# A change to a kernel

A Trainium2 kernel in Tile for eight cores. Each change is traced through the code before it is run; then its result is given, and at the end why.

## The inputs

From the reference program:

~~~python
D_MODEL = 2048
BATCH = 1
SEQ = 256
DEPTH = 1
HEAD_DIM = 64
Q_BLOCK = 128
A_GROUPS = ((128, 1), (512, 4), (2048, 16))
A_HEADS_PER_GROUP = 4
A_HEADS = A_HEADS_PER_GROUP * len(A_GROUPS)
B_HEADS = 8
B_KV_HEADS = 2
B_WINDOW = 128
C_HEADS = 12
C_KV_HEADS = 2
CMP_BLOCK = 32
CMP_STRIDE = 16
CMP_HIDDEN = 256
SLC_BLOCK = 64
SLC_TOPK = 16
C_WINDOW = 512
N_BRANCHES = 3
D_FF = 5632
RMS_EPS = 1e-6
NEG_INF = -1e30
A_OUT = A_HEADS_PER_GROUP * HEAD_DIM
B_OUT = B_HEADS * HEAD_DIM
C_OUT = C_HEADS * HEAD_DIM
A_QKV_COLS = 3 * A_HEADS * HEAD_DIM
B_Q_COLS = B_HEADS * HEAD_DIM
B_KV_COLS = 2 * B_KV_HEADS * HEAD_DIM
C_Q_COLS = C_HEADS * HEAD_DIM
C_KV_COLS = 6 * C_KV_HEADS * HEAD_DIM
C_GATE_COLS = 3 * C_HEADS
GATE_COLS = N_BRANCHES * D_MODEL
IN_COLS = A_QKV_COLS + B_Q_COLS + B_KV_COLS + C_Q_COLS + C_KV_COLS + C_GATE_COLS + GATE_COLS
kernel_name = 'hybrid_dilated_sink_nsa_macaron'
_drawn_inputs = setup_float32
def setup_float32(seed: int = 0) -> dict:
    key = jax.random.key(0)
    ks = jax.random.split(key, 18)
    f32 = jnp.float32
    def dense(k, shape, fan_in):
        return jax.random.normal(k, shape, f32) * (fan_in ** -0.5)
    def gain(k, shape):
        return 1.0 + 0.05 * jax.random.normal(k, shape, f32)
    return {
        'x': jax.random.normal(ks[0], (BATCH, SEQ, D_MODEL), f32),
        'ffn1_norm': gain(ks[1], (DEPTH, D_MODEL)),
        'ffn1_w_gu': dense(ks[2], (DEPTH, D_MODEL, 2 * D_FF), D_MODEL),
        'ffn1_w_down': dense(ks[3], (DEPTH, D_FF, D_MODEL), D_FF),
        'mix_norm': gain(ks[4], (DEPTH, D_MODEL)),
        'w_in': dense(ks[5], (DEPTH, D_MODEL, IN_COLS), D_MODEL),
        'qk_gain': gain(ks[6], (DEPTH, 3, 2, HEAD_DIM)),
        'sinks': 0.5 * jax.random.normal(ks[7], (DEPTH, B_HEADS), f32),
        'cmp_pos': 0.02 * jax.random.normal(ks[8], (DEPTH, 2, CMP_BLOCK, HEAD_DIM), f32),
        'cmp_w1': dense(ks[9], (DEPTH, 2, CMP_BLOCK * HEAD_DIM, CMP_HIDDEN), CMP_BLOCK * HEAD_DIM),
        'cmp_w2': dense(ks[10], (DEPTH, 2, CMP_HIDDEN, HEAD_DIM), CMP_HIDDEN),
        'w_branch_a': dense(ks[11], (DEPTH, A_OUT, D_MODEL), A_OUT),
        'w_branch_b': dense(ks[12], (DEPTH, B_OUT, D_MODEL), B_OUT),
        'w_branch_c': dense(ks[13], (DEPTH, C_OUT, D_MODEL), C_OUT),
        'w_out': dense(ks[14], (DEPTH, D_MODEL, D_MODEL), D_MODEL),
        'ffn2_norm': gain(ks[15], (DEPTH, D_MODEL)),
        'ffn2_w_gu': dense(ks[16], (DEPTH, D_MODEL, 2 * D_FF), D_MODEL),
        'ffn2_w_down': dense(ks[17], (DEPTH, D_FF, D_MODEL), D_FF),
    }
def setup_float32(seed=0):
    import zlib
    import numpy as np
    out = dict(_drawn_inputs(seed))
    spreads = {}
    factors = {'qk_gain': 3.224, 'sinks': 33.146, 'cmp_pos': 8.0, 'ffn2_norm': 2.906}
    for name, (base, spread) in spreads.items():
        noise = np.random.default_rng([zlib.crc32(name.encode()), seed]).standard_normal(out[name].shape)
        drawn = base * np.exp(spread * noise) if base else spread * noise
        out[name] = __import__('jax').numpy.asarray(drawn.astype(out[name].dtype))
    for name, factor in factors.items():
        out[name] = (out[name] * factor).astype(out[name].dtype)
    return out
def setup_inputs():
    return {k: jnp.asarray(v).astype(jnp.bfloat16) for k, v in setup_float32(0).items()}
~~~

## The kernel

This version passes the check below. Parts that the changes do not touch are left out, as marked.

~~~python
import numpy as np
from concourse import bass, mybir
BF = mybir.dt.bfloat16
F32 = mybir.dt.float32
AF = mybir.ActivationFunctionType
OP = mybir.AluOpType
AX = mybir.AxisListType
RG = [list(range(8))]
ALL = ("core_a", "core_b", "hbm")
EPS = 1e-6
NEG = -1e30
def input_shard_spec():
# ... lines 13 to 21 left out
def _tables():
# ... lines 23 to 40 left out
    tok = np.concatenate([relc, valid], 1).reshape(2, 128, 17)
# ... lines 42 to 84 left out
    fl = np.zeros((8, 128, 10), np.float32)
# ... lines 86 to 95 left out
    ident = np.eye(128, dtype=np.float32)
# ... lines 97 to 100 left out
def kernel(tc, ins, outs):
# ... lines 102 to 114 left out
    pid = nc.partition_id()
    pair = pid // 2
    hq = pid % 2
    grp = pid // 4
    out = outs[0]
    V, S, T, G, Y = nc.vector, nc.scalar, nc.tensor, nc.gpsimd, nc.sync
    ds = bass.ds
    E = mybir.EngineType
    def after(dma, ins_):
        tc.add_manual_dep(
            dma.ins,
            ins_.ins.name,
            mybir.DependencyInfo(mybir.DependencyClass.Sync, mybir.DependencyReason.DATA),
            reason="pace of the loads",
        )
# ... lines 130 to 136 left out
    ):
        def acc():
            return accp.tile([128, 2, 256], F32, name="acc", tag="acc")
        def aux(shape=(128, 512), dt=F32):
            return auxp.tile(list(shape), dt, name="aux", tag="aux")
# ... lines 142 to 147 left out
        S.dma_start(out=idb[:], in_=d_id[:, :])
        S.dma_start(out=gall[:], in_=ins["ffn1_norm"][0].rearrange("(k p) -> k p", p=128))
        for q in range(4):
            Y.dma_start(out=x_sb[:, :, q * 512 : (q + 1) * 512], in_=x_d[:, :, q * 512 : (q + 1) * 512])
        S.preload_act_table_set("silu_and_others")
        ident, blk = idb[:, 0:128], idb[:, 128:256]
        def load_gu(name, wgu):
            w = ins[name][0].rearrange("(k p) n -> p k n", p=128)
            for kc in range(8):
                ks = slice(2 * kc, 2 * kc + 2)
                if kc % 4 == 0:
                    k8 = slice(2 * kc, 2 * kc + 8)
                    Y.dma_start(out=wgu[:, k8, 704:768], in_=w[:, k8, ds(pid * 704 + (5632 + 640), 64)])
                Y.dma_start(out=wgu[:, ks, 0:704], in_=w[:, ks, ds(pid * 704, 704)])
                Y.dma_start(out=wgu[:, ks, 768:1408], in_=w[:, ks, ds(pid * 704 + 5632, 640)])
# ... lines 163 to 165 left out
        for s in range(2):
            cs = slice(1024 * s, 1024 * s + 1024)
            wdd = ins["ffn1_w_down"][0]
            Y.dma_start(out=wd1[:, 0:3, cs], in_=wdd[0:384, cs].rearrange("(k p) n -> p k n", p=128))
            Y.dma_start(out=wd1[:, 3:5, cs], in_=wdd[384:640, cs].rearrange("(k p) n -> p k n", p=128))
            Y.dma_start(out=wd1[0:64, 5, cs], in_=wdd[640:704, cs])
        win = ins["w_in"][0].rearrange("(k p) n -> p k n", p=128)
        wqg = sb.tile([128, 16, 1380], BF, name="wqg", tag="R2")
        wq = wqg[:, :, 0:612]
        wg = wqg[:, :, 612:1380].rearrange("p k (b n) -> p k b n", b=3)
# ... lines 176 to 183 stand in the diff
        gmix = sb.tile([128, 2, 2], BF, name="gmix")
        for s in range(2):
            G.dma_start(out=xs_sb[:, :, s, :], in_=x_d[:, :, ds(pid * 128 + 1024 * s, 128)])
            for i, n in enumerate(("mix_norm", "ffn2_norm")):
                G.dma_start(out=gmix[:, i, s : s + 1], in_=ins[n][0:1, ds(pid * 128 + 1024 * s, 128)].rearrange("a p -> p a"))
        fl = sb.tile([128, 10], F32, name="fl")
        G.dma_start(out=fl[:], in_=d_fl[ds(pid, 1), :, :].rearrange("a p f -> (a p) f"))
        oh = sb.tile([14, 5], BF, name="oh")
        G.dma_start(out=oh[:], in_=d_oneh[ds(pid, 1), :, :].rearrange("a p f -> (a p) f"))
        gb = sb.tile([14, 128], BF, name="gb")
        G.dma_start(out=gb[:], in_=d_gb[:, :])
        qkg = ins["qk_gain"][0].rearrange("a b d -> (a b) d")
        G.dma_start(out=gb[0:6, 0:64], in_=qkg)
        G.dma_start(out=gb[7:13, 64:128], in_=qkg)
        maskt = sb.tile([128, 5, 256], BF, name="maskt")
        G.dma_start(out=maskt[:], in_=d_mask[ds(hq, 1), :, :].rearrange("a p f -> (a p) f"))
        tok = sb.tile([128, 17], F32, name="tok")
        G.dma_start(out=tok[:], in_=d_tok[ds(hq, 1), :, :].rearrange("a p f -> (a p) f"))
        sl = sb.tile([128, 3], F32, name="sl")
        G.dma_start(out=sl[:], in_=d_sl[ds(pair, 1), :, :].rearrange("a p f -> (a p) f"))
        rows = sb.tile([1, 72], BF, name="rows")
        G.dma_start(out=rows[0:1, 0:64], in_=qkg[5:6, :])
        G.dma_start(out=rows[0:1, 64:72], in_=ins["sinks"][:, :])
        posr = sb.tile([32, 128], BF, name="posr")
        G.dma_start(out=posr[:], in_=ins["cmp_pos"][0].rearrange("v (j t) d -> (v j) (t d)", t=2))
        cw2 = sb.tile([128, 2, 2, 64], BF, name="cw2")
        G.dma_start(out=cw2[:], in_=ins["cmp_w2"][0].rearrange("v (h p) d -> p v h d", p=128))
# ... lines 211 to 218 left out
        hident = sb.tile([128, 128], BF, name="hident")
# ... lines 220 to 258 left out
        def gate_up(rhs, ss, rname, wgu, name, ksplit, mid=None):
            hid = sb.tile([128, 6, 256], BF, name=name + "_hid", tag="hid")
# ... lines 261 to 292 left out
        KB = (5, 0, 1, 2, 3, 4)
        def kn(kb):
            return 128 if kb < 5 else 64
        def evac(dst, src, i):
            if i % 2 == 0:
                return V.tensor_copy(dst, src)
            return S.activation(dst, src, AF.Copy)
        hid = gate_up(lambda n: xg[:, n, :], ss1[:], "r1", wgu1, "f1", 12)
# ... lines 301 to 308 left out
        ys = [sb.tile([128, 8, 256], BF, name=f"f1_y{s}", tag=f"y{s}") for s in range(2)]
# ... lines 310 to 313 left out
        def dn_pair(s, r):
            a = acc()
            for q in range(2):
                dn(a, q, 8 * s + r + q, KB, q == 0, q == 1)
            return evac(ys[s][:, r : r + 2, :], a[:], r // 2)
        a0, a1 = acc(), acc()
# ... lines 320 to 328 left out
        def reduce8(z, width=256):
            a = aux((128, 256))
            for r in range(8):
                T.matmul(a[:], lhsT=hident[:], rhs=z[:, r, :], start=(r == 0), stop=(r == 7))
            return a
        def send_x(xs, gidx, s, es, nm, sqs, ps):
            snd = sb.tile([128, 128 + 2 * s], F32, name=f"{nm}_s{s}", tag=f"s{s}")
            S.activation(snd[:, 0:128].bitcast(BF), xs, AF.Copy, scale=g2[:, gidx, s : s + 1])
            sq = wk.tile([128, 256], BF, name="sq", tag="sq")
            V.tensor_tensor(sq[:], xs, xs, op=OP.mult)
            sqs.append(sq)
            if s == 1:
                for h in range(2):
                    T.matmul(ps[:, h : h + 1], lhsT=sqs[0][:, h * 128 : (h + 1) * 128], rhs=onesb[:, 0:1], start=True, stop=False)
                    T.matmul(ps[:, h : h + 1], lhsT=sqs[1][:, h * 128 : (h + 1) * 128], rhs=onesb[:, 0:1], start=False, stop=True)
# ... lines 344 to 346 left out
            return [sb.tile([128, 8, 128 + 2 * s], F32, name=f"{nm}_e{s}", tag=f"e{s}") for s in range(2)]
        def rhs_of(es):
            return lambda n: es[n // 8][:, n % 8, 0:128].bitcast(BF)
        def stats_of(es, nm):
            ss = sb.tile([128, 2], F32, name=nm + "_ss")
            i = V.tensor_reduce(ss[:], es[1][:, :, 128:130].rearrange("p r h -> p h r"), axis=AX.X, op=OP.add)
            return ss, i
        zs = [sb.tile([128, 8, 256], BF, name=f"f1_z{s}", tag=f"z{s}") for s in range(2)]
# ... lines 355 to 361 stand in the diff
        def qblk(b):
            return acq[b // 2][:, b % 2, :]
        def qmm(b, n):
            M = 128 if b < 4 else 100
            T.matmul(qblk(b)[0:M], lhsT=wq[:, n, b * 128 : b * 128 + M], rhs=rhs(n), start=(n == 0 and b % 2 == 0), stop=(n == 15 and (b % 2 == 1 or b == 4)))
        with tc.collective(replica_groups=RG, shared_outs=[zs[0][:], zs[1][:], es[0][:], es[1][:]], sems=4) as cc:
            n_ = cc.remote_dma_broadcast_einops(zs[0][:], ys[0][:], remote_sem=cc.sems[0], rearrange=A2A)
            cc.wait_inc(cc.sems[0], n_, acquire=[zs[0][:]])
            ev = dn_pair(1, 0)
            for kc in range(4, 8):
                d = load_wq(kc)
                if kc == 4:
                    after(d, ev)
            Y.dma_start(out=wq[:, :, 576:612], in_=win[:, :, 4608:4644])
            dn_pair(1, 2)
            dn_pair(1, 4)
            a = reduce8(zs[0])
            V.scalar_tensor_tensor(x1[:, 0, :], a[:], 1.0, xres[:, 0, :], op0=OP.mult, op1=OP.add)
            sqs = []
# ... lines 381 to 387 stand in the diff
                for b in range(5):
                    qmm(b, n)
            a = reduce8(zs[1])
            ps = aux((128, 2))
            V.scalar_tensor_tensor(x1[:, 1, :], a[:], 1.0, xres[:, 1, :], op0=OP.mult, op1=OP.add)
            for b in range(5):
                qmm(b, 4)
            snd = send_x(x1[:, 1, :], 0, 1, es, "m", sqs, ps)
            n_ = cc.remote_dma_broadcast_einops(es[1][:], snd[:], remote_sem=cc.sems[3], repeat=AG)
            cc.wait_inc(cc.sems[3], n_, acquire=[es[1][:]])
            for n in range(5, 8):
                for b in range(5):
                    qmm(b, n)
# ... lines 401 to 416 stand in the diff
        V.tensor_copy(gn[:], pg[:])
        cgt = sb.tile([128, 256], F32, name="cgt")
        E2 = ov.tile([68, 72, 256], BF, name="E2", offset=0)
        Y.dma_start(out=E2[64:68], in_=d_aug[:, :, :])
        for n in range(8, 12):
            for b in range(5):
# ... lines 423 to 430 stand in the diff
                sq = wk.tile([128, 256], BF, name="sqq", tag="sq")
                S.activation(sq[0:M], q[0:M], AF.Square)
# ... lines 433 to 451 stand in the diff
            def gmm(i, n):
                dblk, b = i // 3, i % 3
                T.matmul(gblk(i), lhsT=wg[:, n, b, dblk * 128 : (dblk + 1) * 128], rhs=rhs(n), start=(n == 0 and i % 2 == 0), stop=(n == 15 and i % 2 == 1))
# ... lines 455 to 483 stand in the diff
        cgl = sb.tile([128, 128], F32, name="cgl")
        V.tensor_copy(cgl[64:100], cgt[64:100, ds(hq * 128, 128)])
        T.transpose(pgt[:], cgl[64:100, :], identf[64:100, 64:100])
        cth = sb.tile([128, 36], F32, name="cth")
        S.activation(cth[:], pgt[:], AF.Tanh, scale=0.5)
        cg = sb.tile([128, 9], F32, name="cg")
        V.tensor_scalar(cg[:], cth[:, ds(pair * 9, 9)], 0.5, 0.5, op0=OP.mult, op1=OP.add)
        prow = aux((128, 72))
        T.matmul(prow[:], lhsT=one1[:], rhs=rows[:], start=True, stop=True)
        kgb = sb.tile([128, 72], F32, name="kgb")
        V.tensor_copy(kgb[:], prow[:])
        sink = sb.tile([128, 2], F32, name="sink")
        V.tensor_copy(sink[:], kgb[:, ds(pair * 2 + 64, 2)])
        nsink = sb.tile([128, 2], F32, name="nsink")
        V.tensor_scalar(nsink[:], sink[:], -1.0, None, op0=OP.mult)
        bcmp = sb.tile([128, 3, 15], F32, name="bcmp")
        for j in range(3):
            V.tensor_scalar(bcmp[:, j, :], tok[:, 0:15], sl[:, j : j + 1], None, op0=OP.mult)
        T3 = sb.tile([128, 2, 16, 16], BF, name="T3")
        ppos = aux((128, 32), BF)
        T.transpose(ppos[:], posr[:], ident[0:32, 0:32])
        V.tensor_copy(T3[:, :, :, 15].rearrange("p v j -> p (v j)"), ppos[:])
        th = sb.tile([128, 6, 256], BF, name="th")
        for i in range(6):
            if i % 2 == 0:
                for i2 in (i, i + 1):
                    for n in range(8, 16):
                        gmm(i2, n)
# ... lines 512 to 520 stand in the diff
        wAC = wmix[:, 2048:3072].rearrange("p (a n) -> p a n", a=4)
        wo = wmix[:, 3072:7168].rearrange("p (k n) -> p k n", k=16)
        Y.dma_start(out=wB, in_=ins["w_branch_b"][0].rearrange("(p k) n -> k p n", k=128))
        wc_d = ins["w_branch_c"][0].rearrange("(p k) n -> k p n", k=192)
        Y.dma_start(out=wC, in_=wc_d[0:128])
        Y.dma_start(out=wAC[0:64], in_=ins["w_branch_a"][0].rearrange("(p k) n -> k p n", k=64))
        Y.dma_start(out=wAC[64:128], in_=wc_d[128:192])
        wo_d = ins["w_out"][0].rearrange("(k p) n -> p k n", p=128)
        for s in range(2):
            Y.dma_start(out=wo[:, :, s * 128 : (s + 1) * 128], in_=wo_d[:, :, ds(pid * 128 + 1024 * s, 128)])
        wgu2 = sb.tile([128, 16, 1408], BF, name="wgu2", tag="R2")
        load_gu("ffn2_w_gu", wgu2)
        def qap(u, k=68):
# ... lines 534 to 668 stand in the diff
        sc = sb.tile([128, 3, 15], F32, name="sc")
        V.tensor_tensor(sc[:], pcc[:, :, 0:15], bcmp[:], op=OP.add)
        mc3 = sb.tile([128, 3], F32, name="mc3")
        V.tensor_reduce(mc3[:], sc[:], axis=AX.X, op=OP.max, negate=True)
        pcb = sb.tile([128, 3, 16], BF, name="pcb")
# ... lines 674 to 697 stand in the diff
            evac(dst, ocs[j], j)
        S.preload_act_table_set("silu_and_others")
        EO = ov.tile([128, 3, 8, 128], BF, name="EO", offset=36864)
        MG = [sb.tile([128, 8, 256], BF, name=f"MG{d}", tag=f"y{d}") for d in range(2)]
        fs = es_pair("n")
        rhs2 = rhs_of(fs)
        x2 = sb.tile([128, 2, 256], F32, name="x2")
        mg = sb.tile([128, 2, 256], BF, name="mg")
        with tc.collective(replica_groups=RG, shared_outs=[EO[:], MG[0][:], MG[1][:], fs[0][:], fs[1][:]], sems=5) as cc:
            n_ = cc.remote_dma_broadcast_einops(EO[:], osb[:], remote_sem=cc.sems[0], repeat="R p b f -> S p b R f")
            cc.wait_inc(cc.sems[0], n_, acquire=[EO[:]])
            def eo(b, p, lo=0, hi=128):
                return EO[lo:hi, b, 2 * p : 2 * p + 2, :].rearrange("p r f -> p (r f)")
            for dblk in range(2):
                dsl = slice(dblk * 128, (dblk + 1) * 128)
                ab, ac, aa = acc(), acc(), acc()
                for p in range(4):
                    T.matmul(ab[:, 0, :], lhsT=wB[:, p, dsl], rhs=eo(0, p), start=(p == 0), stop=(p == 3))
                for p in range(4):
                    T.matmul(aa[:, 0, :], lhsT=wAC[0:64, p, dsl], rhs=eo(2, p, 0, 64), start=(p == 0), stop=(p == 3))
                for p in range(4):
                    T.matmul(ac[:, 0, :], lhsT=wC[:, p, dsl], rhs=eo(1, p), start=(p == 0), stop=False)
                for p in range(4):
                    T.matmul(ac[:, 0, :], lhsT=wAC[64:128, p, dsl], rhs=eo(2, p, 64, 128), start=False, stop=(p == 3))
                tb = wk.tile([128, 3, 256], F32, name="tb", tag="tb", bufs=1)
                V.scalar_tensor_tensor(tb[:, 0, :], th[:, 3 * dblk + 1, :], 1.0, ab[:, 0, :], op0=OP.add, op1=OP.mult)
# ... lines 724 to 727 left out
                n_ = cc.remote_dma_broadcast_einops(MG[dblk][:], mg[:, dblk, :], remote_sem=cc.sems[1 + dblk], repeat=AG)
                cc.wait_inc(cc.sems[1 + dblk], n_, acquire=[MG[dblk][:]])
            ao = [acc(), acc()]
            def omm(s, dblk):
                for r in range(8):
                    T.matmul(ao[s][:, 0, :], lhsT=wo[:, 2 * r + dblk, s * 128 : (s + 1) * 128], rhs=MG[dblk][:, r, :], start=(dblk == 0 and r == 0), stop=(dblk == 1 and r == 7))
# ... lines 734 to 737 left out
            for s in range(2):
                omm(s, 1)
                V.scalar_tensor_tensor(x2[:, s, :], ao[s][:, 0, :], 0.5, x1[:, s, :], op0=OP.mult, op1=OP.add)
                if s == 1:
                    ps = aux((128, 2))
                snd = send_x(x2[:, s, :], 1, s, fs, "n", sqs, ps)
                n_ = cc.remote_dma_broadcast_einops(fs[s][:], snd[:], remote_sem=cc.sems[3 + s], repeat=AG)
                cc.wait_inc(cc.sems[3 + s], n_, acquire=[fs[s][:]])
        ss3, ssi = stats_of(fs, "n")
        wd2 = sb.tile([128, 6, 2048], BF, name="wd2", tag="wd")
        wdd = ins["ffn2_w_down"][0]
        for kb in range(6):
            n = kn(kb)
            d = Y.dma_start(out=wd2[0:n, kb, :], in_=wdd[kb * 128 : kb * 128 + n, :])
            if kb == 0:
                after(d, ssi)
        x2t = sb.tile([128, 2, 2, 128], F32, name="x2t", tag="xres")
        def x2_transposed():
            pxt = aux((128, 2, 2, 128))
            for h in range(2):
                for s in range(2):
# ... lines 759 to 804 stand in the diff
~~~

## The check

Each version is built for the chip and then run in the instruction-level simulator with its race detector on. The run must end, and the outputs must be finite and agree with the reference within bounds. A version can fail by a data race, a semaphore race, a deadlock, NaN or inf, wrong values, a read of memory that it has not written, or a refusal by the build. The simulator fills memory that was never written with NaN and refuses most reads of bytes that still belong to an earlier tile. Tile gives a tile its slot at its first write; tiles of one tag take their slots in the order in which the code first writes them, while other ready work may be reordered; a deadlock over slots is found when the kernel is built.

## Change 1, to the kernel above

~~~diff
--- before.py
+++ after.py
@@ -176,8 +176,13 @@
         def load_wq(kc):
             ks = slice(2 * kc, 2 * kc + 2)
             return Y.dma_start(out=wq[:, ks, 0:576], in_=win[:, ks, ds(pid * 576, 576)])
+        def load_wg(kc, b):
+            ks = slice(8 * kc, 8 * kc + 8)
+            return Y.dma_start(out=wg[:, ks, b, :], in_=win[:, ks, ds(pid * 256 + (4644 + 2048 * b), 256)])
         for kc in range(4):
             load_wq(kc)
+        for b in range(3):
+            load_wg(0, b)
         identf = sb.tile([128, 128], F32, name="identf")
         G.dma_start(out=identf[:], in_=d_idf[:, :])
         xs_sb = sb.tile([128, 2, 2, 128], BF, name="xs_sb")
@@ -355,7 +360,7 @@
         es = es_pair("m")
         rhs = rhs_of(es)
         x1 = sb.tile([128, 2, 256], F32, name="x1")
-        qs = sb.tile([64, 9, 256], BF, name="qs")
+        qs = sb.tile([128, 5, 256], BF, name="qs")
         acq = [acc() for _ in range(3)]
         A2A = "R p S f -> S p R f"
         AG = "R p f -> S p R f"
@@ -381,7 +386,11 @@
             snd = send_x(x1[:, 0, :], 0, 0, es, "m", sqs, None)
             n_ = cc.remote_dma_broadcast_einops(es[0][:], snd[:], remote_sem=cc.sems[1], repeat=AG)
             cc.wait_inc(cc.sems[1], n_, acquire=[es[0][:]])
-            dn_pair(1, 6)
+            ev = dn_pair(1, 6)
+            for b in range(2):
+                d = load_wg(1, b)
+                if b == 0:
+                    after(d, ev)
             n_ = cc.remote_dma_broadcast_einops(zs[1][:], ys[1][:], remote_sem=cc.sems[2], rearrange=A2A)
             cc.wait_inc(cc.sems[2], n_, acquire=[zs[1][:]])
             for n in range(4):
@@ -401,16 +410,8 @@
         S.preload_act_table_set("natural_log_exp_and_others")
         ss2, ssi = stats_of(es, "m")
         cw1 = sb.tile([128, 2, 16, 256], BF, name="cw1", tag="xall")
-        wgd = win
-        def load_wg(kc, b):
-            ks = slice(8 * kc, 8 * kc + 8)
-            return Y.dma_start(out=wg[:, ks, b, :], in_=win[:, ks, ds(pid * 256 + (4644 + 2048 * b), 256)])
-        for b in range(3):
-            d = load_wg(0, b)
-            if b == 0:
-                after(d, ssi)
-        for b in range(3):
-            load_wg(1, b)
+        d = load_wg(1, 2)
+        after(d, ssi)
         gn = sb.tile([128, 5], F32, name="gn")
         pg = aux((128, 5))
         T.matmul(pg[:], lhsT=gb[:], rhs=oh[:], start=True, stop=True)
@@ -423,8 +424,10 @@
                 qmm(b, n)
         rb2, ms2 = rstd_bcast(ss2[:], "r2", want_ms=True)
         E2v = E2[0:64].rearrange("p (r i) f -> p r i f", r=8)
-        AGU = "R p i f -> S p R i f"
-        with tc.collective(replica_groups=RG, shared_outs=[E2[0:64]], sems=2) as cc:
+        mcs = [wk.tile([128, 256], F32, name="mc", tag="mc", bufs=5) for b in range(5)]
+        for b in range(5):
+            G.tensor_scalar(mcs[b][:], ms2[:], fl[:, 5 + b : 6 + b], None, op0=OP.mult)
+        with tc.collective(replica_groups=RG, shared_outs=[E2[0:64]], sems=1) as cc:
             def norm_a(b):
                 M = 128 if b < 4 else 64
                 q = qblk(b)
@@ -433,19 +436,22 @@
                 return sq
             def norm_b(b, sq):
                 M = 128 if b < 4 else 64
-                q = qblk(b)
                 pss = aux((128, 256))
                 T.matmul(pss[0:M], lhsT=blk[0:M, 0:M], rhs=sq[0:M], start=True, stop=True)
-                vv = wk.tile([128, 256], F32, name="mc", tag="mc", bufs=3)
-                V.tensor_scalar(vv[0:M], ms2[0:M], fl[0:M, 5 + b : 6 + b], None, op0=OP.mult)
+                vv = mcs[b]
                 V.scalar_tensor_tensor(vv[0:M], pss[0:M], fl[0:M, b : b + 1], vv[0:M], op0=OP.mult, op1=OP.add)
+            def norm_c(b):
+                M = 128 if b < 4 else 64
+                vv = mcs[b]
                 S.activation(vv[0:M], vv[0:M], AF.Ln)
                 S.activation(vv[0:M], vv[0:M], AF.Exp, scale=-0.5)
-                V.scalar_tensor_tensor(qs[:, 2 * b, :], q[0:64], gn[0:64, b : b + 1], vv[0:64], op0=OP.mult, op1=OP.mult)
-                if b < 4:
-                    V.scalar_tensor_tensor(qs[:, 2 * b + 1, :], q[64:128], gn[64:128, b : b + 1], vv[64:128], op0=OP.mult, op1=OP.mult)
-                else:
-                    V.tensor_tensor(cgt[64:100], q[64:100], rb2[64:100], op=OP.mult)
+            def norm_d(b):
+                M = 128 if b < 4 else 64
+                return V.scalar_tensor_tensor(qs[0:M, b, :], qblk(b)[0:M], gn[0:M, b : b + 1], mcs[b][0:M], op0=OP.mult, op1=OP.mult)
+            incs = []
+            def send_units(b):
+                for h in range(2 if b < 4 else 1):
+                    incs.append(cc.remote_dma_broadcast_einops(E2v[:, :, 2 * b + h], qs[64 * h : 64 * h + 64, b], remote_sem=cc.sems[0], repeat=AG))
             ag = [acc() for _ in range(3)]
             def gblk(i):
                 return ag[i // 2][:, i % 2, :]
@@ -455,29 +461,48 @@
             for b in (0, 1):
                 for n in range(12, 16):
                     qmm(b, n)
-            sq0, sq1 = norm_a(0), norm_a(1)
+            sqa, sqb = norm_a(0), norm_a(1)
             for b in (2, 3):
                 for n in range(12, 16):
                     qmm(b, n)
-            norm_b(0, sq0)
-            norm_b(1, sq1)
-            sq0, sq1 = norm_a(2), norm_a(3)
+            norm_b(0, sqa)
+            norm_b(1, sqb)
             for n in range(12, 16):
                 qmm(4, n)
+            norm_c(0)
+            sqa = norm_a(2)
+            norm_d(0)
             for i in range(6):
                 gmm(i, 0)
-            norm_b(2, sq0)
-            n_ = cc.remote_dma_broadcast_einops(E2v[:, :, 0:6], qs[:, 0:6], remote_sem=cc.sems[0], repeat=AGU)
-            cc.wait_inc(cc.sems[0], n_, acquire=[E2[0:64]])
-            norm_b(3, sq1)
-            sq0 = norm_a(4)
+            norm_b(2, sqa)
+            norm_c(1)
+            sqb = norm_a(3)
+            norm_d(1)
             for i in range(6):
                 gmm(i, 1)
-            norm_b(4, sq0)
-            n_ = cc.remote_dma_broadcast_einops(E2v[:, :, 6:9], qs[:, 6:9], remote_sem=cc.sems[1], repeat=AGU)
-            cc.wait_inc(cc.sems[1], n_, acquire=[E2[0:64]])
+            norm_b(3, sqb)
+            norm_c(2)
+            sqa = norm_a(4)
+            norm_d(2)
+            for b in range(3):
+                send_units(b)
+            for i in range(6):
+                gmm(i, 2)
+            norm_b(4, sqa)
+            norm_c(3)
+            norm_d(3)
+            norm_c(4)
+            qend = norm_d(4)
+            send_units(3)
+            send_units(4)
+            cc.wait_inc(cc.sems[0], sum(incs), acquire=[E2[0:64]])
+            V.tensor_tensor(cgt[64:100], qblk(4)[64:100], rb2[64:100], op=OP.mult)
+        for v in range(2):
+            for jj in range(2):
+                d = Y.dma_start(out=cw1[:, v, 8 * jj : 8 * jj + 8, :], in_=ins["cmp_w1"][0, v, 1024 * jj : 1024 * jj + 1024].rearrange("(j p) h -> p j h", p=128))
+                after(d, qend)
         S.preload_act_table_set("exp_and_others")
-        for n in range(2, 8):
+        for n in range(3, 8):
             for i in range(6):
                 gmm(i, n)
         pgt = aux((128, 36))
@@ -512,9 +537,6 @@
             gs = wk.tile([128, 256], F32, name="gs", tag="gs")
             tg = V.tensor_tensor(gs[:], gblk(i), rb2[:], op=OP.mult)
             S.activation(th[:, i, :], gs[:], AF.Tanh, scale=0.5)
-            if i == 0:
-                for v in range(2):
-                    d = Y.dma_start(out=cw1[:, v, :, :], in_=ins["cmp_w1"][0, v].rearrange("(j p) h -> p j h", p=128))
         wmix = sb.tile([128, 7168], BF, name="wmix", tag="wd")
         wB = wmix[:, 0:1024].rearrange("p (a n) -> p a n", a=4)
         wC = wmix[:, 1024:2048].rearrange("p (a n) -> p a n", a=4)
@@ -534,135 +556,160 @@
             return E2[0:k, ds(u, 1), ds(hq * 128, 128)].rearrange("p a f -> p (a f)")
         def kap(u):
             return E2[0:68, ds(u, 1), :].rearrange("p a f -> p (a f)")
-        for v in range(2):
+        SL = [(pair + 4 * g, pair + (12 + 4 * g)) for g in range(3)]
+        SL += [(pair * 2 + (36 + j), 44 + grp) for j in range(2)]
+        SL += [(pair * 3 + (48 + j), grp + (64 + 4 * i)) for j in range(3) for i in range(2)]
+        mC = maskt[:, 4:5, :].to_broadcast([128, 2, 256])
+        groups = [((0, 1), maskt[:, 0:2, :]), ((2,), maskt[:, 2:3, :])]
+        groups += [((3, 4), maskt[:, 3:4, :].to_broadcast([128, 2, 256]))]
+        groups += [((5 + 2 * j, 6 + 2 * j), mC) for j in range(3)]
+        sps = {}
+        gps = {}
+        def mask_mm(slots, mk):
+            a = acc()
+            gps[slots[0]] = a
+            T.matmul(a[:, 0 : len(slots), :], lhsT=ident, rhs=mk, start=True, stop=False)
+        def score_mm(slots):
+            a = gps[slots[0]]
+            for k, i in enumerate(slots):
+                T.matmul(a[:, k, :], lhsT=qap(SL[i][0]), rhs=kap(SL[i][1]), start=False, stop=(k == len(slots) - 1))
+                sps[i] = a[:, k, :]
+        nmx = sb.tile([128, 10], F32, name="nmx")
+        den = sb.tile([128, 10], F32, name="den")
+        cf = sb.tile([128, 10], F32, name="cf")
+        es2 = sb.tile([128, 2], F32, name="es2")
+        P0 = sb.tile([128, 8, 256], BF, name="P0", tag="z0")
+        P1 = sb.tile([128, 8, 256], BF, name="P1", tag="z1")
+        PT0 = sb.tile([128, 6, 2, 128], BF, name="PT0", tag="hid")
+        PT1 = sb.tile([128, 6, 2, 128], BF, name="PT1")
+        dgs = sb.tile([128, 9, 128], BF, name="dgs")
+        vt = sb.tile([128, 2, 6, 64], BF, name="vt")
+        osb = sb.tile([128, 3, 128], BF, name="osb")
+        VU = [24 + pair, 28 + pair, 32 + pair, 46 + grp, 66 + grp, 70 + grp]
+        cg3 = cg[:].rearrange("p (j b) -> p j b", b=3)
+        def Ps(i, n=1):
+            t_, k_ = (P0, i) if i < 5 else (P1, i - 5)
+            return t_[:, k_, :] if n == 1 else t_[:, k_ : k_ + n, :]
+        def PTs(i, n):
+            t_, k_ = (PT0, i) if i < 5 else (PT1, i - 5)
+            return t_[:, k_ : k_ + n]
+        def v_transposes(h):
+            pv = aux((128, 6, 64), BF)
+            for i, u in enumerate(VU):
+                T.transpose(pv[:, i, :], E2[0:64, ds(u, 1), h * 128 : (h + 1) * 128].rearrange("p a f -> p (a f)"), ident[0:64, 0:64])
+            S.activation(vt[:, h], pv[:], AF.Copy)
+        def t3_copies(v):
             for par in range(2):
                 srcv = E2[0:64, ds(grp + (60 + 2 * v), 1), :].rearrange("p a (n j t) -> p (a t) j n", j=8, t=2)
                 V.tensor_copy(T3[64 * par : 64 * par + 64, v, 0:8, 0:15], srcv[:, par, :, 0:15])
                 G.tensor_copy(T3[64 * par : 64 * par + 64, v, 8:16, 0:15], srcv[:, par, :, 1:16])
-        SL = [(pair + 4 * g, pair + (12 + 4 * g)) for g in range(3)]
-        SL += [(pair * 2 + (36 + j), 44 + grp) for j in range(2)]
-        SL += [(pair * 3 + (48 + j), grp + (64 + 4 * i)) for j in range(3) for i in range(2)]
-        groups = [((0, 1), maskt[:, 0:2, :]), ((2,), maskt[:, 2:3, :])]
-        groups += [((3, 4), maskt[:, 3:4, :].to_broadcast([128, 2, 256]))]
-        groups += [((5 + 2 * j, 6 + 2 * j), maskt[:, 4:5, :].to_broadcast([128, 2, 256])) for j in range(3)]
-        sc_ps = {}
-        for slots, mk in groups:
-            a = acc()
-            n = len(slots)
-            T.matmul(a[:, 0:n, :], lhsT=ident, rhs=mk, start=True, stop=False)
-            for k, i in enumerate(slots):
-                T.matmul(a[:, k, :], lhsT=qap(SL[i][0]), rhs=kap(SL[i][1]), start=False, stop=(k == n - 1))
-                sc_ps[i] = a[:, k, :]
-            sc_ps[("g", slots[0])] = a
-        VU = [24 + pair, 28 + pair, 32 + pair, 46 + grp, 66 + grp, 70 + grp]
-        vt = sb.tile([128, 2, 6, 64], BF, name="vt")
-        for h in range(2):
-            pv = aux((128, 6, 64), BF)
-            for i, u in enumerate(VU):
-                T.transpose(pv[:, i, :], E2[0:64, ds(u, 1), h * 128 : (h + 1) * 128].rearrange("p a f -> p (a f)"), ident[0:64, 0:64])
-            evac(vt[:, h], pv[:], h)
-        nmx = sb.tile([128, 10], F32, name="nmx")
-        V.tensor_reduce(nmx[:, 0:1], sc_ps[("g", 0)][:], axis=AX.XY, op=OP.max, negate=True)
-        V.tensor_reduce(nmx[:, 1:2], sc_ps[2], axis=AX.X, op=OP.max, negate=True)
-        V.tensor_tensor(nmx[:, 0:1], nmx[:, 0:1], nmx[:, 1:2], op=OP.min)
-        V.tensor_reduce(nmx[:, 2:4], sc_ps[("g", 3)][:], axis=AX.X, op=OP.max, negate=True)
-        V.tensor_tensor(nmx[:, 2:4], nmx[:, 2:4], nsink[:], op=OP.min)
-        es2 = sb.tile([128, 2], F32, name="es2")
-        V.tensor_tensor(es2[:], nmx[:, 2:4], sink[:], op=OP.add)
-        for j in range(3):
-            V.tensor_reduce(nmx[:, 4 + 2 * j : 6 + 2 * j], sc_ps[("g", 5 + 2 * j)][:], axis=AX.X, op=OP.max, negate=True)
-        P0 = sb.tile([128, 8, 256], BF, name="P0", tag="z0")
-        P1 = sb.tile([128, 8, 256], BF, name="P1", tag="z1")
-        def Ps(i, n=1):
-            t_, k_ = (P0, i) if i < 5 else (P1, i - 5)
-            return t_[:, k_, :] if n == 1 else t_[:, k_ : k_ + n, :]
-        den = sb.tile([128, 10], F32, name="den")
-        S.activation(Ps(0, 2), sc_ps[("g", 0)][:], AF.Exp, bias=nmx[:, 0:1], accum_out=den[:, 0:1])
-        S.activation(Ps(2), sc_ps[2], AF.Exp, bias=nmx[:, 0:1], accum_out=den[:, 1:2])
-        for j in range(2):
-            S.activation(Ps(3 + j), sc_ps[3 + j], AF.Exp, bias=nmx[:, 2 + j : 3 + j], accum_out=den[:, 2 + j : 3 + j])
-        S.activation(es2[:], es2[:], AF.Exp)
-        for i in range(6):
-            S.activation(Ps(5 + i), sc_ps[5 + i], AF.Exp, bias=nmx[:, 4 + i : 5 + i], accum_out=den[:, 4 + i : 5 + i])
-        V.tensor_tensor(den[:, 0:1], den[:, 0:1], den[:, 1:2], op=OP.add)
-        V.tensor_tensor(den[:, 2:4], den[:, 2:4], es2[:], op=OP.add)
-        cf = sb.tile([128, 10], F32, name="cf")
-        cg3 = cg[:].rearrange("p (j b) -> p j b", b=3)
-        V.reciprocal(cf[:, 0:1], den[:, 0:1])
-        for i in range(3):
-            V.tensor_scalar(Ps(i), Ps(i), cf[:, 0:1], None, op0=OP.mult)
-        V.reciprocal(cf[:, 2:4], den[:, 2:4])
-        for j in range(2):
-            V.tensor_scalar(Ps(3 + j), Ps(3 + j), cf[:, 2 + j : 3 + j], None, op0=OP.mult)
-        for j in range(3):
+        def diag(k, c):
+            V.tensor_scalar(dgs[:, k, :], ident, cf[:, c : c + 1], None, op0=OP.mult)
+        def transposed(i0, n, dk, e):
+            tp = aux((128, n, 2, 128))
+            for i in range(n):
+                for h in range(2):
+                    T.matmul(tp[:, i, h, :], lhsT=Ps(i0 + i)[:, h * 128 : (h + 1) * 128], rhs=dgs[:, dk[i], :], start=True, stop=True)
+            evac(PTs(i0, n), tp[:], e)
+        def pv_mm(o, i, vi, first, last):
+            for h in range(2):
+                T.matmul(o, lhsT=vt[:, h, vi, :], rhs=PTs(i, 1)[:, 0, h, :], start=(first and h == 0), stop=(last and h == 1))
+        def exp_c(j):
+            for i in (2 * j, 2 * j + 1):
+                S.activation(Ps(5 + i), sps[5 + i], AF.Exp, bias=nmx[:, 4 + i : 5 + i], accum_out=den[:, 4 + i : 5 + i])
+        def max_c(j):
+            V.tensor_reduce(nmx[:, 4 + 2 * j : 6 + 2 * j], gps[5 + 2 * j][:], axis=AX.X, op=OP.max, negate=True)
+        def coef_c(j):
             c2 = slice(4 + 2 * j, 6 + 2 * j)
             V.reciprocal(cf[:, c2], den[:, c2])
             V.tensor_tensor(cf[:, c2], cf[:, c2], cg3[:, j, 1:3], op=OP.mult)
             for i in range(2):
-                k = 5 + 2 * j + i
-                V.tensor_scalar(Ps(k), Ps(k), cf[:, k - 1 : k], None, op0=OP.mult)
+                diag(3 + 2 * j + i, 4 + 2 * j + i)
+        for slots, mk in groups:
+            mask_mm(slots, mk)
+        score_mm((0, 1))
+        score_mm((2,))
+        score_mm((3, 4))
+        v_transposes(0)
+        V.tensor_reduce(nmx[:, 0:1], gps[0][:], axis=AX.XY, op=OP.max, negate=True)
+        V.tensor_reduce(nmx[:, 1:2], sps[2], axis=AX.X, op=OP.max, negate=True)
+        V.tensor_tensor(nmx[:, 0:1], nmx[:, 0:1], nmx[:, 1:2], op=OP.min)
+        t3_copies(0)
+        score_mm((5, 6))
+        v_transposes(1)
+        V.tensor_reduce(nmx[:, 2:4], gps[3][:], axis=AX.X, op=OP.max, negate=True)
+        V.tensor_tensor(nmx[:, 2:4], nmx[:, 2:4], nsink[:], op=OP.min)
+        V.tensor_tensor(es2[:], nmx[:, 2:4], sink[:], op=OP.add)
+        score_mm((7, 8))
+        score_mm((9, 10))
+        S.activation(Ps(0, 2), gps[0][:], AF.Exp, bias=nmx[:, 0:1], accum_out=den[:, 0:1])
+        S.activation(Ps(2), sps[2], AF.Exp, bias=nmx[:, 0:1], accum_out=den[:, 1:2])
+        t3_copies(1)
+        for j in range(2):
+            S.activation(Ps(3 + j), sps[3 + j], AF.Exp, bias=nmx[:, 2 + j : 3 + j], accum_out=den[:, 2 + j : 3 + j])
+        S.activation(es2[:], es2[:], AF.Exp)
+        max_c(0)
+        V.tensor_tensor(den[:, 0:1], den[:, 0:1], den[:, 1:2], op=OP.add)
+        V.reciprocal(cf[:, 0:1], den[:, 0:1])
+        diag(0, 0)
+        max_c(1)
+        exp_c(0)
+        V.tensor_tensor(den[:, 2:4], den[:, 2:4], es2[:], op=OP.add)
+        V.reciprocal(cf[:, 2:4], den[:, 2:4])
+        diag(1, 2)
+        diag(2, 3)
         pc = aux((128, 4, 16))
         for v in range(2):
             for hh in range(2):
                 for j in range(16):
                     T.matmul(pc[:, 2 * v + hh, :], lhsT=cw1[:, v, j, hh * 128 : (hh + 1) * 128], rhs=T3[:, v, j, :], start=(j == 0), stop=(j == 15))
-        pcs = sb.tile([128, 4, 16], F32, name="pcs")
-        V.tensor_copy(pcs[:], pc[:])
+        transposed(0, 2, (0, 0), 0)
+        max_c(2)
+        exp_c(1)
+        pcs = sb.tile([128, 4], F32, name="pcs")
+        V.tensor_copy(pcs[:], pc[:, :, 15])
         ch = sb.tile([128, 4, 15], F32, name="ch")
-        V.tensor_tensor(ch[:], pcs[:, :, 0:15], pcs[:, :, 15:16].to_broadcast([128, 4, 15]), op=OP.add)
+        V.tensor_tensor(ch[:], pc[:, :, 0:15], pcs[:].rearrange("p (a o) -> p a o", o=1).to_broadcast([128, 4, 15]), op=OP.add)
         cth2 = sb.tile([128, 4, 15], F32, name="cth2")
         S.activation(cth2[:], ch[:], AF.Tanh, scale=0.5)
-        chd = sb.tile([128, 4, 15], F32, name="chd")
-        V.scalar_tensor_tensor(chd[:], cth2[:], 1.0, ch[:], op0=OP.add, op1=OP.mult)
         chb = sb.tile([128, 4, 15], BF, name="chb")
-        V.tensor_scalar(chb[:], chd[:], 0.5, None, op0=OP.mult)
-        PT0 = sb.tile([128, 6, 2, 128], BF, name="PT0", tag="hid")
-        PT1 = sb.tile([128, 6, 2, 128], BF, name="PT1")
-        def PTs(i, n):
-            t_, k_ = (PT0, i) if i < 5 else (PT1, i - 5)
-            return t_[:, k_ : k_ + n]
-        def transposed(i0, n, e):
-            tp = aux((128, n, 2, 128), BF)
-            for i in range(n):
-                for h in range(2):
-                    T.transpose(tp[:, i, h, :], Ps(i0 + i)[:, h * 128 : (h + 1) * 128], ident)
-            evac(PTs(i0, n), tp[:], e)
-        def pv_mm(o, i, vi, first, last):
-            for h in range(2):
-                T.matmul(o, lhsT=vt[:, h, vi, :], rhs=PTs(i, 1)[:, 0, h, :], start=(first and h == 0), stop=(last and h == 1))
-        osb = sb.tile([128, 3, 128], BF, name="osb")
-        transposed(0, 2, 0)
-        transposed(2, 1, 1)
+        V.scalar_tensor_tensor(chb[:], cth2[:], 1.0, ch[:], op0=OP.add, op1=OP.mult)
+        transposed(2, 1, (0,), 1)
+        coef_c(0)
+        exp_c(2)
+        oA = acc()[:, 0, 0:128]
+        for g in range(3):
+            pv_mm(oA[0:64, :], g, g, g == 0, g == 2)
         pkv = aux((16, 2, 64))
         for v in range(2):
             for hh in range(2):
                 T.matmul(pkv[0:15, v, :], lhsT=chb[:, 2 * v + hh, :], rhs=cw2[:, v, hh, :], start=(hh == 0), stop=(hh == 1))
-        ckv = sb.tile([16, 2, 64], F32, name="ckv")
-        V.tensor_copy(ckv[0:15], pkv[0:15])
+        ckv = sb.tile([16, 64], F32, name="ckv")
+        V.tensor_scalar(ckv[0:15], pkv[0:15, 0, :], 0.5, None, op0=OP.mult)
         vc = sb.tile([16, 64], BF, name="vc")
-        V.tensor_copy(vc[0:15], ckv[0:15, 1, :])
+        V.tensor_scalar(vc[0:15], pkv[0:15, 1, :], 0.5, None, op0=OP.mult)
         csq = sb.tile([16, 64], F32, name="csq")
         cst = sb.tile([16, 2], F32, name="cst")
-        S.activation(csq[0:15], ckv[0:15, 0, :], AF.Square, accum_out=cst[0:15, 0:1])
+        S.activation(csq[0:15], ckv[0:15], AF.Square, accum_out=cst[0:15, 0:1])
         G.tensor_scalar(cst[0:15, 1:2], cst[0:15, 0:1], 1.0 / 64, EPS, op0=OP.mult, op1=OP.add)
         crs = sb.tile([16, 1], F32, name="crs")
         G.tensor_tensor(crs[0:15], cst[0:15, 1:2], mhalf[0:15, 0:1], op=OP.pow)
+        transposed(3, 2, (1, 2), 1)
+        coef_c(1)
+        V.tensor_copy(osb[0:64, 2, :], oA[0:64, :])
+        transposed(5, 2, (3, 4), 0)
+        oB = acc()[:, 0, 0:128]
+        for j in range(2):
+            pv_mm(oB[64 * j : 64 * j + 64, :], 3 + j, 3, True, True)
+        S.activation(osb[:, 0, :], oB[:], AF.Copy)
         kc = sb.tile([16, 64], BF, name="kc")
-        V.scalar_tensor_tensor(kc[0:15], ckv[0:15, 0, :], crs[0:15], kgb[0:15, 0:64], op0=OP.mult, op1=OP.mult)
-        oA = acc()[:, 0, 0:128]
-        for g in range(3):
-            pv_mm(oA[0:64, :], g, g, g == 0, g == 2)
-        V.tensor_copy(osb[0:64, 2, :], oA[0:64, :])
-        transposed(3, 2, 0)
-        transposed(5, 2, 1)
+        V.scalar_tensor_tensor(kc[0:15], ckv[0:15], crs[0:15], kgb[0:15, 0:64], op0=OP.mult, op1=OP.mult)
         pkt = aux((64, 16), BF)
         T.transpose(pkt[:, 0:15], kc[0:15], ident[0:15, 0:15])
         kct = sb.tile([64, 16], BF, name="kct")
         V.tensor_copy(kct[:, 0:15], pkt[:, 0:15])
-        oB = acc()[:, 0, 0:128]
-        for j in range(2):
-            pv_mm(oB[64 * j : 64 * j + 64, :], 3 + j, 3, True, True)
-        S.activation(osb[:, 0, :], oB[:], AF.Copy)
+        transposed(7, 2, (5, 6), 1)
+        coef_c(2)
         pcc = aux((128, 3, 16))
         for j in range(3):
             T.matmul(pcc[:, j, 0:15], lhsT=qap(pair * 3 + (48 + j), 64), rhs=kct[:, 0:15], start=True, stop=True)
@@ -674,24 +721,26 @@
         dc3 = sb.tile([128, 3], F32, name="dc3")
         for j in range(3):
             S.activation(pcb[:, j, 0:15], sc[:, j, :], AF.Exp, bias=mc3[:, j : j + 1], accum_out=dc3[:, j : j + 1])
-        V.reciprocal(dc3[:], dc3[:])
-        V.scalar_tensor_tensor(dc3[:], dc3[:], tok[:, 16:17], cg3[:, :, 0], op0=OP.mult, op1=OP.mult)
-        for j in range(3):
-            V.tensor_scalar(pcb[:, j, 0:15], pcb[:, j, 0:15], dc3[:, j : j + 1], None, op0=OP.mult)
-        transposed(7, 2, 0)
-        transposed(9, 2, 1)
         ocs = []
-        for j in range(3):
+        def c_out(j):
             oC = acc()[:, 0, 0:128]
             o = oC[0:64, :] if j == 0 else oC[64:128, :]
             for i in range(2):
                 pv_mm(o, 5 + 2 * j + i, 4 + i, i == 0, False)
             ocs.append(o)
+        transposed(9, 2, (7, 8), 0)
+        c_out(0)
+        V.reciprocal(dc3[:], dc3[:])
+        V.scalar_tensor_tensor(dc3[:], dc3[:], tok[:, 16:17], cg3[:, :, 0], op0=OP.mult, op1=OP.mult)
+        for j in range(3):
+            V.tensor_scalar(pcb[:, j, 0:15], pcb[:, j, 0:15], dc3[:, j : j + 1], None, op0=OP.mult)
+        c_out(1)
         tpc = aux((16, 3, 128), BF)
         for j in range(3):
             T.transpose(tpc[0:15, j, :], pcb[:, j, 0:15], ident)
         pct = sb.tile([16, 3, 128], BF, name="pct")
         V.tensor_copy(pct[0:15], tpc[0:15])
+        c_out(2)
         for j in range(3):
             T.matmul(ocs[j], lhsT=vc[0:15, :], rhs=pct[0:15, j, :], start=False, stop=True)
             dst = osb[0:64, 1, :] if j == 0 else osb[64:128, j, :]
@@ -759,46 +808,63 @@
                     T.transpose(pxt[:, h, s, :], x2[:, s, h * 128 : (h + 1) * 128], identf[:])
             V.tensor_copy(x2t[:], pxt[:])
         hid = gate_up(rhs2, ss3[:], "r3", wgu2, "f2", 12, mid={10: x2_transposed})
-        ys = [sb.tile([128, 2048], BF, name=f"f2_y{h}", tag=f"y{h}") for h in range(2)]
-        zs = [sb.tile([128, 8, 256], BF, name=f"f2_z{h}", tag=f"z{h}") for h in range(2)]
-        FO = [sb.tile([128, 2, 8, 128], BF, name=f"FO{h}", tag=f"e{h}") for h in range(2)]
-        def d2(a, h, n4, kbs, first, last):
+        pieces = [(0, 0, 256), (1, 0, 128), (1, 128, 128)]
+        yp, zp, fp = [], [], []
+        for k, (s, t0, nt) in enumerate(pieces):
+            yp.append(sb.tile([128, 8, nt], BF, name=f"f2_y{k}", tag="y0" if k == 0 else f"y1{k}"))
+            zp.append(sb.tile([128, 8, nt], BF, name=f"f2_z{k}", tag="z0" if k == 0 else f"z1{k}"))
+            fp.append(sb.tile([128, nt // 128, 8, 128], BF, name=f"FO{k}", tag="e0" if k == 0 else f"e1{k}"))
+        def d2(a, q, k, r, kbs, first, last):
+            s, t0, nt = pieces[k]
+            m = 8 * s + r
             for j, kb in enumerate(kbs):
                 n = kn(kb)
-                T.matmul(a[:], lhsT=hid[0:n, kb, h * 128 : (h + 1) * 128], rhs=wd2[0:n, kb, n4 * 512 : (n4 + 1) * 512], start=(first and j == 0), stop=(last and j == len(kbs) - 1))
-        def acc1():
-            return accp.tile([128, 512], F32, name="a2", tag="acc")
-        def d2_evac(a, h, n4):
-            evac(yr[h][:, 4 * (n4 % 2) : 4 * (n4 % 2) + 4, n4 // 2, :], a[:].rearrange("p (r f) -> p r f", r=4), n4)
-        yr = [y[:].rearrange("p (r s f) -> p r s f", r=8, s=2) for y in ys]
-        with tc.collective(replica_groups=RG, shared_outs=[zs[0][:], zs[1][:], FO[0][:], FO[1][:]], sems=4) as cc:
-            al = [acc1() for _ in range(2)]
-            for n4 in range(2):
-                d2(al[n4], 0, n4, KB[:5], True, False)
-            for n4 in range(2):
-                d2(al[n4], 0, n4, KB[5:], False, True)
-                d2_evac(al[n4], 0, n4)
-            for n4 in range(2, 4):
-                a = acc1()
-                d2(a, 0, n4, KB, True, True)
-                d2_evac(a, 0, n4)
-            def send_y(h):
-                n_ = cc.remote_dma_broadcast_einops(zs[h][:], ys[h][:].rearrange("p (r f) -> p r f", r=8), remote_sem=cc.sems[2 * h], rearrange=A2A)
-                cc.wait_inc(cc.sems[2 * h], n_, acquire=[zs[h][:]])
-            def finish_half(h):
-                a = reduce8(zs[h])
-                fo = sb.tile([128, 256], BF, name=f"fo{h}")
-                V.tensor_tensor(fo[:], a[:], x2t[:, h].rearrange("p s f -> p (s f)"), op=OP.add)
-                n_ = cc.remote_dma_broadcast_einops(FO[h][:], fo[:].rearrange("p (s f) -> p s f", s=2), remote_sem=cc.sems[2 * h + 1], repeat="R p s f -> S p s R f")
-                cc.wait_inc(cc.sems[2 * h + 1], n_, acquire=[FO[h][:]])
+                T.matmul(a[:, q, 0:nt], lhsT=wd2[0:n, kb, m * 128 : (m + 1) * 128], rhs=hid[0:n, kb, t0 : t0 + nt], start=(first and j == 0), stop=(last and j == len(kbs) - 1))
+        def d2_pair(k, r):
+            a = acc()
+            nt = pieces[k][2]
+            for q in range(2):
+                d2(a, q, k, r + q, KB, q == 0, q == 1)
+            evac(yp[k][:, r : r + 2, :], a[:, :, 0:nt], r // 2)
+        with tc.collective(replica_groups=RG, shared_outs=[t_[:] for t_ in zp + fp], sems=6) as cc:
+            def send_y(k):
+                n_ = cc.remote_dma_broadcast_einops(zp[k][:], yp[k][:], remote_sem=cc.sems[2 * k], rearrange=A2A)
+                cc.wait_inc(cc.sems[2 * k], n_, acquire=[zp[k][:]])
+            def finish(k):
+                s, t0, nt = pieces[k]
+                nh = nt // 128
+                a = aux((128, nh, 128))
+                for h in range(nh):
+                    for r in range(8):
+                        T.matmul(a[:, h, :], lhsT=zp[k][:, r, h * 128 : (h + 1) * 128], rhs=hident[:], start=(r == 0), stop=(r == 7))
+                fo = sb.tile([128, nh, 128], BF, name=f"fo{k}")
+                h0 = t0 // 128
+                V.tensor_tensor(fo[:], a[:], x2t[:, h0 : h0 + nh, s, :], op=OP.add)
+                n_ = cc.remote_dma_broadcast_einops(fp[k][:], fo[:], remote_sem=cc.sems[2 * k + 1], repeat="R p h f -> S p h R f")
+                cc.wait_inc(cc.sems[2 * k + 1], n_, acquire=[fp[k][:]])
+            a0, a1 = acc(), acc()
+            for a, r in ((a0, 0), (a1, 2)):
+                for q in range(2):
+                    d2(a, q, 0, r + q, KB[:5], q == 0, False)
+            for a, r in ((a0, 0), (a1, 2)):
+                for q in range(2):
+                    d2(a, q, 0, r + q, KB[5:], False, q == 1)
+                evac(yp[0][:, r : r + 2, :], a[:], r // 2)
+            d2_pair(0, 4)
+            d2_pair(0, 6)
             send_y(0)
-            for n4 in range(4):
-                a = acc1()
-                d2(a, 1, n4, KB, True, True)
-                d2_evac(a, 1, n4)
-                if n4 == 2:
-                    finish_half(0)
+            for r in (0, 2, 4, 6):
+                d2_pair(1, r)
             send_y(1)
-            finish_half(1)
-        for h in range(2):
-            Y.dma_start(out=out[0, h * 128 : (h + 1) * 128, :], in_=FO[h][:].rearrange("p s r f -> p (s r f)"))
+            d2_pair(2, 0)
+            finish(0)
+            d2_pair(2, 2)
+            d2_pair(2, 4)
+            d2_pair(2, 6)
+            send_y(2)
+            finish(1)
+            finish(2)
+        for k, (s, t0, nt) in enumerate(pieces):
+            for h in range(nt // 128):
+                r0 = t0 + h * 128
+                Y.dma_start(out=out[0, r0 : r0 + 128, s * 1024 : (s + 1) * 1024], in_=fp[k][:, h].rearrange("p r f -> p (r f)"))
~~~

### Trace

1. The hunks in order.
 - `load_wg` moves up, with three early loads into `wg` rows 0:8 (tag R2).
 - `qs` becomes [128, 5, 256].
 - `load_wg(1, 0..1)` follows `dn_pair(1, 6)`, and `load_wg(1, 2)` follows `ssi`.
 - Five `mc` tiles are filled on GpSimd, and the collective uses one semaphore.
 - The norm splits into b, c and d, with nine sends into E2.
 - `cw1` loads after `qend`.
 - Attention is reordered: masks come first and `dgs` diagonals scale P inside the transposing matmul. The compressed path loses copies.
 - `ffn2` down is split into three pieces, with new tags y11, y12, z11, z12, e11, e12 and six semaphores.

2. Gate loads. The slice is `ks = slice(8 * kc, 8 * kc + 8)`. The calls are (0,0), (0,1), (0,2), then (1,0), (1,1), then (1,2), so all 16 rows of all three b are covered. `win` and `wg` are defined before the new place. `wg` covers columns 612:1380 of `wqg`, disjoint from `wq` 0:612, in a tile that `load_wq(0)` already opens. Could `after(d, ev)` get something without `.ins`? `dn_pair` returns `evac(...)`, and r//2 = 3 gives the returned ScalarE activation. That activation needs nothing from these loads, so the wait on Y closes.

3. gmm coverage. n = 0, 1, 2 run inside the collective, then `range(3, 8)`, then 8..15 in the later loop. Each n runs once; start comes at n=0 on even i and stop at n=15 on odd i. Three `acq` and three `ag` tiles hold six banks, as they did before the change.

4. Norm. `mcs[b]` is written over all 128 rows by `G.tensor_scalar(mcs[b][:], ms2[:], fl[:, 5 + b : 6 + b]...)`. Is `ms2` in PSUM, which GpSimd cannot touch? The lines of `rstd_bcast` are left out; the companion `rb2` must be SBUF, because the Trainium skill's PSUM page allows a VectorE instruction only one PSUM tensor input and `gblk(i)` is already that one. Nothing printed puts `ms2` elsewhere. Five tiles with bufs=5 are first written in order, so no slot is awaited.
 For b=0, `norm_b(0)` adds `pss`, `norm_c(0)` takes Ln and Exp, and `norm_d(0)` reads PSUM `qblk(0)`, `gn` and `mcs[0]`. Rows match on every operand, so no quadrant mismatch appears. b=4 uses M=64. `sqa` and `sqb` are reassigned only after `norm_b` used them: norm_a(2) after norm_b(0), norm_a(3) after norm_b(1), norm_a(4) after norm_b(2).

5. Sends. Is `qs[64:128, 4]` sent unwritten? `range(2 if b < 4 else 1)` sends only h=0 for b=4. Units 2b+h cover 0..8, the former order; each destination `E2v[:, :, 2 * b + h]` is [64, 8, 256], fitting "R p f -> S p R f". Could one semaphore let a partial count pass? There is one wait, for `sum(incs)` over all nine sends, and every core sends the same nine, so the full sum means all have landed. The first E2 read in attention follows that acquire. `cgt` is written inside the block, before `cgl` reads it.

6. `cw1`: two v times two jj of 1024 rows, j=8 each, tile `8*jj + j`; this matches the former 16. `qend` depends on none of these loads. The first read, in `pc`, follows in program order.

7. PSUM slots in attention. `mask_mm` takes six `acc` tiles, as the old score loop did; their predecessors are read by `norm_d`, the `gs` ops and `cgt` earlier. Each mask starts its own bank and `score_mm` adds with start=False; the mask matmul set the bits over exactly the columns added to. `oA` is the seventh tile and awaits group 0, read by the two reduces and Exp before. `oB` awaits group (2,), and the three `oC` await (3,4), (5,6) and (7,8), read by Exp calls that come earlier.
 For aux, if two slots: pc, tp(0,2), tp(2,1). `tp(2,1)` awaits `pcs` and `ch`, both before it. pkv, tp(3,2), tp(5,2), pkt, tp(7,2), pcc, tp(9,2) and tpc each find the tile two back read earlier. No cycle forms.

8. Diagonals. `dgs` slots: 0 from cf0, 1 and 2 from cf2 and cf3, 3..8 from cf4..cf9. Slot 8 is the last, within nine. `transposed(9, 2, (7, 8), 0)` follows `coef_c(2)`; `(5, 2, (3, 4))` follows `coef_c(0)`; `(7, 2, (5, 6))` follows `coef_c(1)`. The product lhsT=P [q,k] with rhs=diag(c) gives P[q,k]·c[q] at [k,q], the scaled transpose. Output n=2 is 2·2·128·4 = 2048 bytes, one bank. Restarting in that bank clears bits but not data, as the PSUM page says, and every region is finished in one matmul. The coefficient is now rounded to bf16, a relative 2^-9, harmless.

9. Compressed path. `ch` reads one PSUM input and SBUF `pcs`. `chb` lacks the 0.5, which returns in `ckv` and `vc`; the value is equal. `c_out(j)` leaves each own bank open and the final `vc` matmul stops it.

10. Last stage. Pieces are (0,0,256), (1,0,128), (1,128,128). `d2` starts at q=0 only; q=1 meets cleared bits and overwrites. KB[:5] then KB[5:] covers all six blocks. At piece 2, r=6, m = 14 and 15. `finish` multiplies z^T by `hident`, giving [token, feature]; `x2t[:, h0:h0+nh, s, :]` is [128, nh, 128] with the same layout. h0 is 0, 0, 1. The output write takes 128 rows by 1024 columns, four in total, covering 256 by 2048. Semaphores 2k and 2k+1 reach 5 of six, one wait each.

11. Space. Six new tags at 2048 bytes add 12288; `dgs` adds 2304; `mc` +2048 and `qs` −2048 cancel. Known large tiles: R2 45056, `wgu1` of the same size (whether E2 and EO at offset 0..43008 lie over it is unseen), wd 24576, xall 16384, y and z 8192 each, e 8256, hid 3072. With printed small tiles and scratch the sum comes near 205 to 212 thousand bytes, against about 208 KiB. The pool lines and `gate_up` scratch are left out, so the total cannot be formed; this remains an open risk of refusal.

12. Weighing. No read before a write, no slot cycle and no semaphore ambiguity was found. The riskiest new access is the nine remote writes into E2 under one semaphore, closed by `cc.wait_inc(cc.sems[0], sum(incs), acquire=[E2[0:64]])`. The residual doubts are SBUF space and the memory of `ms2`, both resting on unseen lines. A pass is forecast.

Verdict before the run: it passes the check (chance of passing: 71 in 100).

### Result

The version was refused by the build.

~~~text
ValueError: Not enough space for pool "wk" with 15 kb per partition, max_allocated=0 in MemoryType.SB. There was 2.0625 kb per partition left
Pool allocated at kernel.py:133
~~~

## Trying a fix

Step 11 flagged this space risk. Pool wk asks 15 kb and finds 2.0625 kb: 15360 − 2112 = 13248 bytes short. Folding the six 2048-byte tags into y1, z1 and e1 returns 12288; putting dgs, 2304 bytes, in the idle e0 slot supplies the remaining 960 and more.

~~~diff
--- before.py
+++ after.py
@@ -583,5 +583,5 @@
         PT0 = sb.tile([128, 6, 2, 128], BF, name="PT0", tag="hid")
         PT1 = sb.tile([128, 6, 2, 128], BF, name="PT1")
-        dgs = sb.tile([128, 9, 128], BF, name="dgs")
+        dgs = sb.tile([128, 9, 128], BF, name="dgs", tag="e0")
         vt = sb.tile([128, 2, 6, 64], BF, name="vt")
         osb = sb.tile([128, 3, 128], BF, name="osb")
@@ -810,9 +810,13 @@
         hid = gate_up(rhs2, ss3[:], "r3", wgu2, "f2", 12, mid={10: x2_transposed})
         pieces = [(0, 0, 256), (1, 0, 128), (1, 128, 128)]
-        yp, zp, fp = [], [], []
-        for k, (s, t0, nt) in enumerate(pieces):
-            yp.append(sb.tile([128, 8, nt], BF, name=f"f2_y{k}", tag="y0" if k == 0 else f"y1{k}"))
-            zp.append(sb.tile([128, 8, nt], BF, name=f"f2_z{k}", tag="z0" if k == 0 else f"z1{k}"))
-            fp.append(sb.tile([128, nt // 128, 8, 128], BF, name=f"FO{k}", tag="e0" if k == 0 else f"e1{k}"))
+        yt0 = sb.tile([128, 8, 256], BF, name="f2_y0", tag="y0")
+        yt1 = sb.tile([128, 2, 8, 128], BF, name="f2_y1", tag="y1")
+        zt0 = sb.tile([128, 8, 256], BF, name="f2_z0", tag="z0")
+        zt1 = sb.tile([128, 2, 8, 128], BF, name="f2_z1", tag="z1")
+        ft0 = sb.tile([128, 2, 8, 128], BF, name="FO0", tag="e0")
+        ft1 = sb.tile([128, 2, 8, 128], BF, name="FO1", tag="e1")
+        yp = [yt0[:], yt1[:, 0], yt1[:, 1]]
+        zp = [zt0[:], zt1[:, 0], zt1[:, 1]]
+        fp = [ft0[:], ft1[:, 0:1], ft1[:, 1:2]]
         def d2(a, q, k, r, kbs, first, last):
             s, t0, nt = pieces[k]
@@ -827,5 +831,5 @@
                 d2(a, q, k, r + q, KB, q == 0, q == 1)
             evac(yp[k][:, r : r + 2, :], a[:, :, 0:nt], r // 2)
-        with tc.collective(replica_groups=RG, shared_outs=[t_[:] for t_ in zp + fp], sems=6) as cc:
+        with tc.collective(replica_groups=RG, shared_outs=[zt0[:], zt1[:], ft0[:], ft1[:]], sems=6) as cc:
             def send_y(k):
                 n_ = cc.remote_dma_broadcast_einops(zp[k][:], yp[k][:], remote_sem=cc.sems[2 * k], rearrange=A2A)
~~~

The patch frees 12288 + 2304 = 14592 bytes against 13248 missing, leaving 1344. The e0 slot is idle between the last gmm with n below 8 and the write of fs[0], and dgs is used only in between. New risk: acquire= on half of a shared tile, where earlier waits name whole outputs. The memory of ms2 is unseen, and faults behind the refusal may now show. Chance of passing: 72 in 100.

The patched version passed the check.

The run confirms that the three hunks together bring the pools within the partition and leave the outputs right; none was tested alone, and nothing was run on a chip. The patch cures the fault for the check. It keeps the three pieces with their own semaphores and waits, and gives up only separate slots: `dgs` now waits for the last read of `es[0]`. The five `mc` slots may be another place to trim.

## Why change 1 failed

The deciding rule is Tile's: tiles of one tag share `bufs` slots sized to the largest tile, so a new tag adds its bytes while the old slots stay for their earlier tiles. Before the change the last stage reused `y1`, `z1` and `e1`, `mc` had `bufs=3`, and P was scaled in place without `dgs`, so the pools fitted.

On a chip. The build refuses this version, so no program exists and nothing reaches a chip.

The trace in hindsight. Step 11 reached the right place, but step 12 still forecast a pass. The assumption was that the near-limit sum would fall below about 208 KiB. The sum itself, 205 to 212 thousand bytes, was too low, as the size of the shortage shows. Step 7 also has one small slip without effect: only one reduce reads group 0, since the second reads `sps[2]`.

The growth printed in the diff needed more weight. The new tags, `dgs` and the `mc` rise come to 12288 + 2304 + 2048 = 16640 bytes. Step 11 set `mc` +2048 against `qs` −2048, which is right in bytes, although the two lie in different pools. About 14 KiB of net growth remained, in a kernel whose printed large tiles already take most of the partition. That made refusal the leading forecast.

Step 4 accepted `bufs=5` for slot order alone. Tags `y1`, `z1` and `e1` stood free for reuse in the printed code, and so did `e0` while `dgs` is in use.

To carry over. When a change renames tags by splitting a tile, charge every new tag as extra SBUF, since the old tags stay allocated for their other tiles. The build refuses whenever the net growth exceeds the room left, however small that growth is. Where that room cannot be counted and the kernel is already near 208 KiB, a growth of over ten KiB should weigh refusal above a pass.
